# A change to a kernel

A Trainium2 kernel in raw Bass for eight cores. Each change is traced through the code before it is run; then its result is given, and at the end why.

## The inputs

From the reference program:

~~~python
D_MODEL = 1024
BATCH = 8
SEQ = 2048
DEPTH = 1
CHUNK = 64
N_META = 16
Q_BLOCK = 128
D_MIX = D_MODEL
D_POOL = D_MIX // 2
POOL_WINDOWS = (2, 4, 8, 16)
N_POOL_GROUPS = len(POOL_WINDOWS)
POOL_GROUP = D_POOL // N_POOL_GROUPS
N_HEADS = 4
QK_NOPE = 128
QK_ROPE = 64
V_HEAD = 128
D_ATTN = N_HEADS * V_HEAD
Q_LORA = 256
KV_LORA = 128
ROPE_THETA = 10000.0
EPS = 1e-6
SPLIT_POINTS = (D_POOL, 2 * D_POOL, 2 * D_POOL + Q_LORA,
                2 * D_POOL + Q_LORA + KV_LORA,
                2 * D_POOL + Q_LORA + KV_LORA + QK_ROPE)
D_IN = 2 * D_POOL + Q_LORA + KV_LORA + QK_ROPE + D_ATTN
def setup_inputs(seed: int = 0) -> dict:
    key = jax.random.key(seed)
    ks = jax.random.split(key, 16)
    f32 = jnp.float32
    def nrm(k, shape, scale):
        return jax.random.normal(k, shape, f32) * scale
    return {
        "x": nrm(ks[0], (BATCH, SEQ, D_MODEL), 1.0),
        "meta_tokens": nrm(ks[1], (N_META, D_MODEL), 1.0),
        "norm_g": 1.0 + nrm(ks[2], (DEPTH, D_MODEL), 0.02),
        "w_in": nrm(ks[3], (DEPTH, D_MODEL, D_IN), D_MODEL ** -0.5),
        "q_norm_g": 1.0 + nrm(ks[4], (DEPTH, Q_LORA), 0.02),
        "w_q_b": nrm(ks[5], (DEPTH, Q_LORA, N_HEADS * (QK_NOPE + QK_ROPE)), Q_LORA ** -0.5),
        "kv_norm_g": 1.0 + nrm(ks[6], (DEPTH, KV_LORA), 0.02),
        "w_kv_b": nrm(ks[7], (DEPTH, KV_LORA, N_HEADS * (QK_NOPE + V_HEAD)), KV_LORA ** -0.5),
        "pool_w": nrm(ks[8], (DEPTH, N_POOL_GROUPS, POOL_GROUP, POOL_GROUP), POOL_GROUP ** -0.5),
        "pool_scale": 1.0 + nrm(ks[9], (DEPTH, D_POOL), 0.02),
        "w_out": nrm(ks[10], (DEPTH, D_MIX, D_MODEL), D_MIX ** -0.5),
        "final_norm_g": 1.0 + nrm(ks[11], (D_MODEL,), 0.02),
    }
~~~

## The kernel

This version passes the check below. Parts that the changes do not touch are left out, as marked.

~~~python
import numpy as np
from contextlib import ExitStack
import concourse.bass as bass
import concourse.mybir as mybir
from concourse.bass_utils import run_bass_kernel_spmd
F32 = mybir.dt.float32
BF16 = mybir.dt.bfloat16
AF = mybir.ActivationFunctionType
ALU = mybir.AluOpType
D = 1024
NMETA = 16
EPS = 1e-6
SCALE = float((128 + 64) ** -0.5)
WIN = (2, 4, 8, 16)
NP = 8
NT = 16
NB = 3
def rows_of(t):
# ... lines 19 to 54 stand in the diff
    a, b = 2 * p + 1, 2 * p + 2
# ... lines 56 to 62 stand in the diff
def project(p):
    out = []
    for k, at in PROJECT.items():
# ... lines 66 to 85 stand in the diff
            beside += latents(p + AHEAD)
        steps = attention_steps(p)
# ... lines 88 to 90 left out
        done, at, due = 0, 0, []
        for i, st in enumerate(steps):
# ... lines 93 to 101 left out
            while len(due) > (3 if due[0][2] == 0 else 2):
                ev.append(("pv", due[0]))
                if due[0][2] == 2 * p + 1:
                    ev.append(("ao",) + due[0][:2])
                due.pop(0)
# ... lines 107 to 113 stand in the diff
        assert mine == sorted(mine), k
    at = {e: i for i, e in enumerate(ev)}
    for p in range(NP):
# ... lines 117 to 127 stand in the diff
    assert at["lat", 0] < at["pim",] < at["pi", 0, 0]
    return ev
def build_nc(S):
    assert S == 128 * NT
    L = S + NMETA
    PAD = 48
    LK = PAD + L + 64
    nc = bass.Bass("TRN2", target_bir_lowering=False)
    def din(name, shape):
        return nc.dram_tensor(name, list(shape), F32, kind="ExternalInput").ap()
# ... lines 138 to 157 left out
    step_no = {}
    for e in plan:
        if e[0] == "sc":
            step_no[e[1]] = len(step_no)
    ring, fills = {}, [0] * 8
    for e in plan:
# ... lines 164 to 173 stand in the diff
            ring["scores",] = tuple(fills)
    early = ring["scores",]
# ... lines 176 to 186 left out
    with ExitStack() as es:
        def sem(name):
            return es.enter_context(nc.semaphore(name))
        banks = [es.enter_context(nc.psum_tensor("bank%d" % i, [128, 512], F32)) for i in range(8)]
        sbank, obank, gbank = banks[0:3], banks[3:5], banks[5:8] + banks[0:5]
        def unit_bf(b):
            return gbank[b][:].bitcast(BF16).rearrange("p (c m) -> p c m", c=8)
        lo = [(nc.sbuf_base + 63) // 64 * 64]
        def sb(name, shape, dt, at=None):
            size = (int(np.prod(shape[1:])) * mybir.dt.size(dt) + 63) // 64 * 64
            off = lo[0] if at is None else at
            if at is None:
                lo[0] += size
                assert lo[0] <= nc.sbuf_top, (name, lo[0], nc.sbuf_top)
            return nc.alloc_sbuf_tensor_at(name, list(shape), dt, offset=off)
        wlat = sb("wlat", (128, 8, 448), BF16)
        wag = sb("wag", (128, 8, 512), BF16)
        wpi = sb("wpi", (128, 8, 512), BF16)
        wpg = sb("wpg", (128, 8, 512), BF16)
# ... lines 206 to 208 left out
        wv = sb("wv", (128, 4, 128), BF16)
        wp = sb("wp", (128, 4, 128), BF16)
        ident = sb("ident", (128, 128), BF16)
# ... lines 212 to 214 left out
        psc = sb("psc", (128, 4), F32)
        cst = sb("cst", (128, 4), F32)
# ... lines 217 to 241 stand in the diff
        tb = sb("tb", (128, 3, 272), F32)
        pld = sb("pld", (128, 4, 256), BF16)
        poT = [sb("poT%d" % i, (128, 4, 256), BF16) for i in range(2)]
# ... lines 245 to 251 stand in the diff
        grow = sb("grow", (1, D + 384), F32, at=y_at + 4096)
        junk = sb("junk", (128, D), BF16, at=tcs_at)
# ... lines 254 to 266 left out
        filled = [sem("filled%d" % b) for b in range(8)]
        emptied = [sem("emptied%d" % b) for b in range(8)]
        s_cst, s_kz, s_ones, s_pz, s_hot = sem("s_cst"), sem("s_kz"), sem("s_ones"), sem("s_pz"), sem("s_hot")
        s_ident, s_orow, s_gfin, s_kab = sem("s_ident"), sem("s_orow"), sem("s_gfin"), sem("s_kab")
        s_sq, s_ms, s_rstd, s_xs = sem("s_sq"), sem("s_ms"), sem("s_rstd"), sem("s_xs")
        s_lms, s_lrs, s_cn = sem("s_lms"), sem("s_lrs"), sem("s_cn")
# ... lines 273 to 287 stand in the diff
            return slice(128 * m, 128 * m + 128)
        def edge(p):
            return slice(192 + 256 * p, 320 + 256 * p)
        def head_no(p, hp, h):
            return 4 * p + 2 * hp + h
        def o_ap(p, hp, h, i, lo_, hi_):
            return obank[h][:, 130 * i + lo_:130 * i + hi_]
        def s_bank(st):
            return sbank[step_no[st] % 3]
        def p_of(st):
            return pTb[step_no[st] % 4]
        def pe(e):
            seen = set()
            def first(what):
                if what in seen:
                    return False
                seen.add(what)
                return True
            def after(key):
                b, n = ring[key]
                e.wait_ge(emptied[b], n)
            for ev in plan:
# ... lines 310 to 328 left out
                elif kind == "xtr":
                    t = ev[1]
                    M = rows_of(t)[0]
# ... lines 332 to 338 left out
                elif kind == "lat":
                    t = ev[1]
                    M = rows_of(t)[0]
# ... lines 342 to 349 left out
                    ins.then_inc(filled[b], 1)
                elif kind == "ctr":
# ... lines 352 to 358 stand in the diff
                elif kind == "wa":
                    c = ev[1]
# ... lines 361 to 379 left out
                elif kind == "qr":
# ... lines 381 to 385 left out
                    for half in range(2):
                        for c in range(2):
# ... lines 388 to 411 stand in the diff
                    for g in range(4):
                        for c in range(8):
# ... lines 414 to 429 stand in the diff
                    if first("wp"):
                        e.wait_ge(d_wp, 16)
                    e.wait_ge(s_pld, 4 * p + 2 * k + 2)
                    for g in range(2):
                        ins = e.matmul(bank[:, 256 * g:256 * g + 256], lhsT=wp[:, 2 * k + g, :],
                                       rhs=pld[:, 2 * k + g, :], start=True, stop=True)
# ... lines 436 to 446 stand in the diff
                    if first("wo"):
                        e.wait_ge(d_wo, 64)
                    if first(("pool", p)):
                        after(("pm", p, 0))
# ... lines 451 to 457 stand in the diff
                    ins.then_inc(filled[b], 1)
# ... lines 459 to 469 stand in the diff
                    i, hf = ev[1:]
# ... lines 471 to 479 stand in the diff
                                 stop=False, skip_group_check=True)
                elif kind == "add":
# ... lines 482 to 488 stand in the diff
                                       skip_group_check=True)
                    ins.then_inc(filled[b], 1)
                elif kind == "sc":
                    p, hp, m = st = ev[1]
                    i = step_no[st]
                    if first(("q", p, hp)):
                        after(("qa", p, hp))
# ... lines 496 to 544 stand in the diff
            e.dma_start(out=xt[1][:, :], in_=x_d[0:128, :]).then_inc(d_xt[1], 16)
            for ev in plan:
                kind = ev[0]
                if kind in ON_PE:
                    b, n = ring[ev]
                    bank = gbank[b]
# ... lines 551 to 560 left out
                elif kind == "sq":
                    t = ev[1]
                    M = rows_of(t)[0]
# ... lines 564 to 568 left out
                elif kind == "xtr":
                    t = ev[1]
                    M = rows_of(t)[0]
                    e.wait_ge(filled[b], n)
                    e.activation(out=xn_of(t), in_=unit_bf(b)[:, :, 0:M], func=AF.Copy).then_inc(emptied[b], 1)
                elif kind == "lat":
                    t = ev[1]
                    M = rows_of(t)[0]
# ... lines 577 to 585 left out
                    e.activation(out=sq[0:M, 256:384], in_=lraw[t % 2][0:M, 256:384], func=AF.Square,
                                 accum_out=stat[0:M, c0 + 1:c0 + 2]).then_inc(s_sq, 1)
                elif kind == "ctr":
                    t = ev[1]
                    M = rows_of(t)[0]
                    e.wait_ge(filled[b], n)
                    if t:
# ... lines 593 to 616 stand in the diff
                                 func=AF.Copy).then_inc(emptied[b], 1)
                elif kind == "pi":
                    p, k = ev[1:]
                    e.wait_ge(filled[b], n)
# ... lines 621 to 625 left out
                elif kind == "pg":
                    p, k = ev[1:]
                    e.wait_ge(filled[b], n)
                    if p:
                        b2, n2 = ring["pm", p - 1, k]
# ... lines 631 to 655 left out
                elif kind == "add":
                    i, hf = ev[1:]
# ... lines 658 to 663 left out
                elif kind == "last":
                    i = ev[1]
                    j = NT - 2 + i
                    e.wait_ge(s_gain, i + 1)
                    e.wait_ge(s_ors, j + 1)
                    e.activation(out=xt[i][:, 0:512], in_=xt[i][:, 0:512], func=AF.Copy,
                                 scale=stat[:, SB3 + 2 * j + 1:SB3 + 2 * j + 2]).then_inc(s_la, 1)
# ... lines 671 to 682 stand in the diff
                    b, n = ring[ev]
                    bank = gbank[b]
                if kind == "xs":
                    t = ev[1]
                    M = rows_of(t)[0]
                    if t == 0:
                        for k in range(2):
                            b2, n2 = ring["gb", k]
                            e.wait_ge(emptied[b2], n2)
                    if t >= 3:
                        b2, n2 = ring["xtr", t - 3]
# ... lines 694 to 698 left out
                elif kind == "cn":
                    t = ev[1]
                    M = rows_of(t)[0]
# ... lines 702 to 716 left out
                    if t >= 2:
                        b2, n2 = ring["ctr", t - 2]
                        e.wait_ge(filled[b2], n2)
                    e.tensor_tensor(out=kab[0:M].rearrange("q a h r -> q a (h r)"),
                                    in0=raw[:, 384:448].unsqueeze(1).broadcast_to([M, 2, 64]),
                                    in1=table.rearrange("q (a r) -> q a r", a=2), op=ALU.mult).then_inc(s_kab, 1)
                    e.wait_ge(s_lrs, t + 1)
                    e.scalar_tensor_tensor(out=cn[t % 2][0:M, 0:256], in0=raw[:, 0:256],
                                           scalar=stat[0:M, c0 + 2:c0 + 3], in1=gqkv[0:M, 0:256],
# ... lines 726 to 739 stand in the diff
                    e.tensor_copy(out=wabs[:, c], in_=bank[:, 0:512].rearrange("q (h d) -> q h d", h=4)).then_inc(
                        emptied[b], 1)
# ... lines 742 to 754 stand in the diff
                        e.wait_ge(s_oss, sums_of[ev])
# ... lines 756 to 773 stand in the diff
                        if p == 0:
                            b2, n2 = ring["pim",]
                            e.wait_ge(emptied[b2], n2)
                        for i in range(2):
                            b2, n2 = ring["pi", p, i]
                            e.wait_ge(emptied[b2], n2)
# ... lines 780 to 805 left out
                elif kind == "pm":
                    p, k = ev[1:]
                    b2, n2 = ring["pg", p, k]
# ... lines 809 to 811 left out
                    e.wait_ge(filled[b], n)
# ... lines 813 to 816 left out
                    ins.then_inc(emptied[b], 1)
# ... lines 818 to 848 stand in the diff
                    yj = y[j % 3][:, 512 * hf:512 * hf + 512]
                    if hf == 0:
                        e.wait_ge(d_y[j % 3], 16 * (j // 3 + 1))
                    e.wait_ge(filled[b], n)
                    e.tensor_tensor(out=yj, in0=bank[:, 0:512], in1=yj, op=ALU.add).then_inc(emptied[b], 1)
# ... lines 854 to 860 stand in the diff
                    b, n = ring["lop", i, hf]
                    half = xt[i][:, 512 * hf:512 * hf + 512]
                    e.wait_ge(filled[b], n)
                    e.tensor_tensor(out=half, in0=gbank[b][:, 0:512], in1=half, op=ALU.add).then_inc(emptied[b], 1)
# ... lines 865 to 899 left out
        def pool(e):
# ... lines 901 to 911 left out
            e.memset(cst[:, 1:2], 128 * EPS).then_inc(s_cst, 1)
# ... lines 913 to 921 stand in the diff
                if kind == "sq":
# ... lines 923 to 947 left out
                elif kind == "lat":
                    t = ev[1]
                    c0 = SB2 + 4 * t
                    M = rows_of(t)[0]
# ... lines 952 to 972 left out
        def sync(e):
            def x_load(t):
                M = rows_of(t)[0]
# ... lines 976 to 1036 left out
def make_inputs(inputs, S=2048):
    f = lambda a: np.ascontiguousarray(np.asarray(a, dtype=np.float32))
    L = S + NMETA
    half = 32
# ... lines 1041 to 1054 left out
    shared = {
# ... lines 1056 to 1067 left out
                                   np.asarray(inputs["kv_norm_g"][0])]).reshape(1, D + 384)),
        "p_scale": f(np.asarray(inputs["pool_scale"][0]).reshape(4, 128).T),
# ... lines 1070 to 1076 stand in the diff
    for b in range(x.shape[0]):
        m = dict(shared)
# ... lines 1079 to 1090 left out
~~~

## The check

Each version is built for the chip and then run in the instruction-level simulator with its race detector on. The run must end, and the outputs must be finite and agree with the reference within bounds. A version can fail by a data race, a semaphore race, a deadlock, NaN or inf, wrong values, a read of memory that it has not written, or a refusal by the build. The simulator fills memory that was never written with NaN and refuses most reads of bytes that still belong to an earlier tile.

## Change 1, to the kernel above

~~~diff
--- before.py
+++ after.py
@@ -19,36 +19,41 @@
     return (NMETA, 0) if t == 0 else (128, NMETA + 128 * (t - 1))
 def attention_steps(p):
     return [(p, hp, m) for hp in range(2) for m in range(2 * p + 2)]
-ON_PE = ("gb", "xtr", "lat", "ctr", "wa", "qa", "qr", "v", "ga", "pim", "pi", "pg", "pm", "ot", "op", "lot", "lop")
-AHEAD = 2
+ON_PE = ("gb", "xtr", "lat", "ctr", "wa", "qa", "qr", "ga", "pim", "pi", "pg", "pm", "ot", "vp", "op", "lot", "lop")
+AHEAD = 3
+HEAD = 3
+XR = AHEAD + 1
+LAST_BANKS = (("lot", 1), ("vp", NP - 1, 1), ("lop", 1, 1))
 LATENT = {
     "xtr0": 0.03, "sq0": 0.08, "sq1": 0.081, "xtr1": 0.17, "lat0": 0.27, "lat1": 0.28, "xs0": 0.32, "cn0": 0.34,
-    "cn1": 0.37, "ctr0": 0.43, "xs1": 0.46, "ctr1": 0.52, "qa1": 0.57, "v1": 0.62, "qa0": 0.67, "v0": 0.72, "v2":
-    0.77, "qr0": 0.92, "qr1": 0.95}
+    "cn1": 0.37, "ctr0": 0.43, "xs1": 0.46, "ctr1": 0.52, "qa0": 0.57, "qa1": 0.67, "qr0": 0.82, "qr1": 0.95}
 POOLING = {
     "pi0": 0.03, "pi1": 0.07, "win0": 0.171, "win1": 0.21, "mean0": 0.28, "win2": 0.31, "win3": 0.35, "pm0": 0.48,
     "mean1": 0.75, "pm1": 0.84}
 PROJECT = {
-    "ot": 0.17, "op00": 0.19, "op01": 0.38, "ssq0": 0.53, "op10": 0.56, "op11": 0.64, "fin0": 0.92, "ssq1": 0.96,
-    "fin1": 0.97}
+    "ot": 0.12, "vp0": 0.15, "vp1": 0.17, "op00": 0.21, "op01": 0.38, "ssq0": 0.53, "op10": 0.56, "op11": 0.64, "fin0":
+    0.92, "ssq1": 0.96, "fin1": 0.97}
 EARLY = """
     xs0 gb1 gb0 sq0 xs1 gb2 sq1 rot0 sq2 xtr0 load0 xs2 cn0 xtr1 lat0 xtr2 xs3 cn1 cn2 sq3 load1 lat1 rot1 lat2
-    ctr0 sq4 wa0 sq5 xs4 xtr3 ctr1 load2 ctr2 wa1 load3 lat3 qr00 qr01 xs5 sq6 xtr4 v02 load4 v00 xs6 lat4 qa00
-    xtr5 xtr6 lat5 cn3 ctr3 ga01 ctr4 cn4 ga11 lat6 cn5 sq7 cn6 qa11 qa10 qa01 ctr5 v12 qr10 ga10 ctr6 ga00 sq8
-    pg00 xs7 qr11 v20 load6 qr20 qr21 v01 v21 qa20 v11 pg01 sq9 sc000 pim pi00 pi01 xs8 xs9 win00 xtr7 sc001 sc010
-    pv000 xtr8 lat7 pv001 sc011 lat8 sc100 win01 win02 win03 ao00 pv010 pv011 mean00 pi10 sc101 ctr7 cn7 mean01
-    pi11 sc102 pv100 ao01 ctr8 cn8 qa21 sc103 pm00 v30 sc110 ot0 qa30 v31 y pv101 win10 v10 pm01 sc111 load5 qa31
-    pv102 qr30 pv103 win11 op000 v22 mean10 pg11 win12 op001 pg10 ao10 v32 op010 pv110 sq10 sc112 win13 pm10
-    mean11 op011 ssq0 qr31 pm11 ssq1 fin0 xs10 sc113 fin1 pv111"""
+    ctr0 sq4 wa0 sq5 xs4 xtr3 ctr1 ctr2 wa1 lat3 qr00 qa00 sc000 sc001 xs5 sq6 xtr4 pv000 qa01 cn3 xs6 qr01 lat4
+    ctr3 pv001 sc010 cn4 sc011 ao00 ctr4 xtr5 pv010 load2 xtr6 sq7 qa10 qr10 pv011 lat5 sc100 ao01 xs7 sc101 cn5
+    lat6 pv100 sc102 qa11 pv101 ctr5 sc103 pv102 qr11 cn6 sq8 sc110 pv103 ctr6 ao10 sc111 xtr7 xs8 pv110 sc112
+    qa20 pv111 sc113 qr20 lat7 pv112 xtr8 load3 sc200 cn7 sc201 qa21 pv113 ao11 lat8 pv200 sc202 ctr7 pv201 sc203
+    qr21 load4 cn8 pv202 sc204 ctr8 pv203 sc205 qa30 ga00 pv204 sc210 qr30 pv205 ao20 sc211 ga01 qa31 sc212 pv210
+    qr31 sc213 pv211 ga10 pv212 sc214 ga11 pv213 sc215 sq9 xs9 pg00 ot0 pg01 y vp00 load6 vp01 sq10 xs10 pim pi00
+    pi01 load5 win00 ga20 win01 win02 win03 pi10 mean00 pi11 mean01 xtr9 pm00 pm01 pg10 pg11 ot1 xtr10 win10 win11
+    vp10 win12 vp11 lat9 win13 lat10 mean10 cn9 mean11 cn10 op000 ctr9 sq11 xs11 ctr10 pm10 pm11 op001 qa40 qa41
+    op010 ssq0 fin0 op011 sq12 xs12 ssq1 qr40 qr41 fin1 op100 ga21 xtr11 op101 pg20 xtr12 op110 ssq2 lat11 fin2
+    op111 cn11 lat12 pg21 ssq3 pi20 cn12 ctr11 pi21 fin3 ctr12 win20 sq13 sq14 xs13 xs14 qa50 win21 qa51 win22
+    qr50 win23 mean20 mean21 qr51 pm20 pm21"""
 HOT = {
-    ("xtr", 0): 6, ("lat", 2): 2, ("wa", 1): 2, ("lat", 1): 2, ("v", 1, 0): 2, ("wa", 0): 10, ("ga", 1, 0): 2,
-    ("ctr", 1): 6, ("xtr", 2): 4, ("ctr", 0): 2, ("lat", 5): 2, ("xtr", 1): 6, ("ga", 0, 1): 2, ("qr", 0, 1): 6}
+    ("xtr", 0): 6, ("xtr", 1): 6, ("xtr", 2): 4, ("lat", 1): 2}
 def event_of(name):
     kind = name.rstrip("0123456789")
     digits = name[len(kind):]
     if kind in ("sc", "pv"):
         return kind, tuple(int(d) for d in digits)
-    if kind in ("qa", "qr", "v", "ga", "pi", "pg", "win", "mean", "pm", "ao", "op"):
+    if kind in ("qa", "qr", "ga", "pi", "pg", "win", "mean", "pm", "ao", "vp", "op"):
         return (kind,) + tuple(int(d) for d in digits)
     return (kind, int(digits)) if digits else (kind,)
 def latents(p):
@@ -56,7 +61,7 @@
     what = {"sq0": ("sq", a + 2), "sq1": ("sq", b + 2), "xs0": ("xs", a + 2), "xs1": ("xs", b + 2),
             "xtr0": ("xtr", a), "xtr1": ("xtr", b), "lat0": ("lat", a), "lat1": ("lat", b), "cn0": ("cn", a),
             "cn1": ("cn", b), "ctr0": ("ctr", a), "ctr1": ("ctr", b), "qr0": ("qr", p, 0), "qr1": ("qr", p, 1),
-            "qa0": ("qa", p, 0), "qa1": ("qa", p, 1), "v0": ("v", p, 0), "v1": ("v", p, 1), "v2": ("v", p, 2)}
+            "qa0": ("qa", p, 0), "qa1": ("qa", p, 1)}
     return [(at, what[k]) for k, at in LATENT.items() if what[k][0] not in ("sq", "xs") or what[k][1] <= NT]
 def pooling(p):
     return [(at, (k[:-1], p, int(k[-1]))) for k, at in POOLING.items()]
@@ -66,20 +71,22 @@
         at = {"ssq1": 0.7, "fin0": 0.75, "fin1": 0.84}.get(k, at) if p == NP - 2 else at
         if k == "ot":
             out.append((at, ("ot", p)))
+        elif k[:2] == "vp":
+            out.append((at, ("vp", p, int(k[2]))))
         elif k[:2] == "op":
             out.append((at, ("op", p, int(k[2]), int(k[3]))))
         else:
             out.append((at, (k[:-1], 2 * p + int(k[-1]))))
     return out
 def columns(e):
-    return {"xtr": 1024, "lat": 3584, "ctr": 512, "wa": 512, "qa": 1024, "qr": 1024, "v": 512, "ga": 4096, "pim": 1800,
+    return {"xtr": 1024, "lat": 3584, "ctr": 640, "wa": 512, "qa": 1024, "qr": 1024, "vp": 512, "ga": 4096, "pim": 1800,
             "pi": 4096, "pg": 4096, "pm": 512, "ot": 1024, "op": 4096, "sc": 1024, "pv": 516}.get(e[0], 0)
 def in_order(entries):
     return [e for _, e in sorted(entries, key=lambda x: x[0])]
 def schedule():
     ev = [event_of(name) for name in EARLY.split()]
-    late = [("pv", (1, 1, 2)), ("pv", (1, 1, 3)), ("ao", 1, 1)]
-    for p in range(2, NP):
+    late = [("pv", (HEAD - 1, 1, 2 * HEAD - 2)), ("pv", (HEAD - 1, 1, 2 * HEAD - 1)), ("ao", HEAD - 1, 1)]
+    for p in range(HEAD, NP):
         ev += [("ga", p, 0)] + late + [("ga", p, 1), ("pg", p, 0), ("pg", p, 1)]
         beside = pooling(p) + project(p - 1)
         if p + AHEAD < NP:
@@ -107,7 +114,8 @@
         ev += fill[at:]
         late = [("pv", st) for st in due] + [("ao", p, 1)]
     ev.insert(ev.index(("sc", steps[-3])), ("lot", 0))
-    ev += [("lop", 0, 0)] + late + [("lop", 0, 1), ("lop", 1, 0), ("lot", 1), ("lop", 1, 1)]
+    ev.insert(ev.index(("sc", steps[-1])), ("vp", NP - 1, 0))
+    ev += [("lop", 0, 0)] + late + [("lop", 0, 1), ("lot", 1), ("lop", 1, 0), ("vp", NP - 1, 1), ("lop", 1, 1)]
     ev += [("add", i, hf) for i in range(2) for hf in range(2)] + [("last", 0), ("last", 1)]
     for k in ("sq", "xs", "xtr", "lat", "cn", "ctr", "qr", "win", "mean", "pm", "ssq", "fin", "op", "sc", "pv", "ao"):
         mine = [e for e in ev if e[0] == k]
@@ -117,11 +125,15 @@
         for e in [("ga", p, 0), ("ga", p, 1), ("pi", p, 0), ("pg", p, 0)]:
             assert at["lat", 2 * p + 2] < at[e], e
         assert at["pi", p, 0] < at["pi", p, 1] < at["win", p, 0]
-        if p + 3 < NP:
+        assert max(at["ga", p, 0], at["ga", p, 1]) < min(at["vp", p, 0], at["vp", p, 1])
+        if p + 1 < NP:
+            assert at["ot", p] < at["vp", p, 0] < at["vp", p, 1] < at["op", p, 0, 0]
+            assert p < 2 or at["vp", p - 2, 1] < at["ot", p]
+        if p + XR < NP:
             for k in ("ga", "pi", "pg"):
-                assert max(at[k, p, 0], at[k, p, 1]) < at["xtr", 2 * p + 7], k
-            assert at["sc", (p, 1, 2 * p + 1)] < min(at["qa", p + 3, 0], at["qa", p + 3, 1], at["qr", p + 3, 0])
-            assert at["pv", (p, 1, 2 * p + 1)] < at["v", p + 3, 2]
+                assert max(at[k, p, 0], at[k, p, 1]) < at["xtr", 2 * (p + XR) + 1], k
+            assert at["pv", (p, 1, 2 * p + 1)] < at["cn", 2 * (p + XR) + 1]
+            assert at["sc", (p, 1, 2 * p + 1)] < min(at["qa", p + XR, 0], at["qa", p + XR, 1], at["qr", p + XR, 0])
         if p + 2 < NP:
             for k in ("qa", "qr"):
                 assert max(at[k, p, 0], at[k, p, 1]) < at["ctr", 2 * p + 5], k
@@ -164,10 +176,8 @@
         if e[0] in ON_PE:
             assert e not in ring, e
             b = len(ring) % (NB if ("scores",) in ring else 8)
-            if e == ("lop", 1, 1):
-                b = NB + len(step_no) % 3
-            elif e == ("lot", 1):
-                b = NB + (len(step_no) + 1) % 3
+            if e in LAST_BANKS:
+                b = NB + (len(step_no) + LAST_BANKS.index(e)) % 3
             fills[b] += 1
             ring[e] = (b, fills[b])
         elif e[0] == "sc" and ("scores",) not in ring:
@@ -217,25 +227,25 @@
         stat = sb("stat", (128, 2 * (NT + 1) + 4 * (NT + 1) + 2 * NT + 4), F32)
         SB2, SB3 = 2 * (NT + 1), 6 * (NT + 1)
         SB4 = SB3 + 2 * NT
-        keys = sb("keys", (128, 2, LK), BF16)
-        Vaug = sb("Vaug", (128, NT, 4, 130), BF16)
-        Vedge = sb("Vedge", (128, AHEAD + 1, 4, 130), BF16)
+        keys = sb("keys", (128, 3, LK), BF16)
+        vals = sb("vals", (128, NT, 130), BF16)
+        evals = sb("evals", (128, XR, 130), BF16)
         xt = [sb("xt%d" % i, (128, D), F32) for i in range(3)]
         xs = [sb("xs%d" % i, (128, D), BF16) for i in range(3)]
         sq = sb("sq", (128, D), BF16)
         xm = sb("xm", (128, 8, NMETA), BF16)
-        xnT = [sb("xnT%d" % i, (128, 8, 256), BF16) for i in range(3)]
-        cn = [sb("cn%d" % i, (128, 512), BF16) for i in range(2)]
+        xnT = [sb("xnT%d" % i, (128, 8, 256), BF16) for i in range(XR)]
+        cn = [sb("cn%d" % i, (128, 640), BF16) for i in range(2)]
         lraw = [sb("lraw%d" % i, (128, 448), F32) for i in range(2)]
         kab = sb("kab", (128, 2, 2, 32), F32)
         cqT = [sb("cqT%d" % i, (128, 2, 256), BF16) for i in range(2)]
-        qa = [sb("qa%d" % i, (128, 2, 2, 256), BF16) for i in range(AHEAD + 1)]
+        qa = [sb("qa%d" % i, (128, 2, 2, 256), BF16) for i in range(XR)]
         rot = [sb("rot%d" % i, (128, 768), F32) for i in range(2)]
         tcs_at = lo[0]
         tcs = sb("tcs", (128, 2, 256), F32)
         ident_f = sb("ident_f", (128, 130), F32, at=tcs_at)
-        qr = [sb("qr%d" % i, (128, 2, 512), BF16) for i in range(AHEAD + 1)]
-        sga = [sb("sga%d" % i, (128, 2, 512), F32) for i in range(2)]
+        qr = [sb("qr%d" % i, (128, 2, 256), BF16) for i in range(XR)]
+        sga = [sb("sga%d" % i, (128, 4, 256), F32) for i in range(2)]
         pin = sb("pin", (128, 4, 272), F32)
         sgp = sb("sgp", (128, 4, 256), F32)
         ta = sb("ta", (128, 4, 272), F32)
@@ -245,7 +255,8 @@
         pTb = [sb("pTb%d" % i, (128, 512), BF16) for i in range(4)]
         pTd = [sb("pTd%d" % i, (128, 2, 2, 128), BF16) for i in range(2)]
         rden = sb("rden", (128, 8), F32)
-        ao = [sb("ao%d" % i, (128, 2, 512), BF16) for i in range(2)]
+        ao = [sb("ao%d" % i, (128, 2, 512), BF16) for i in range(3)]
+        oT = [sb("oT%d" % i, (128, 4, 256), BF16) for i in range(2)]
         aoT = [sb("aoT%d" % i, (128, 4, 256), BF16) for i in range(2)]
         y_at = lo[0]
         y = [sb("y%d" % i, (128, D), F32) for i in range(3)]
@@ -273,15 +284,15 @@
         s_qr, s_win, s_pld, s_halo = sem("s_qr"), sem("s_win"), sem("s_pld"), sem("s_halo")
         s_sc, s_ex, s_pv, s_rd, s_ao = sem("s_sc"), sem("s_ex"), sem("s_pv"), sem("s_rd"), sem("s_ao")
         s_oss, s_oms, s_ors, s_fin = sem("s_oss"), sem("s_oms"), sem("s_ors"), sem("s_fin")
-        s_qz, s_half, s_gain, s_la, s_lv, d_last = sem("s_qz"), sem("s_half"), sem("s_gain"), sem("s_la"), sem("s_lv"), sem("d_last")
+        s_cz, s_ckv, s_cv, s_half, s_gain, s_la, s_lv, d_last = sem("s_cz"), sem("s_ckv"), sem("s_cv"), sem("s_half"), sem("s_gain"), sem("s_la"), sem("s_lv"), sem("d_last")
         def xn_of(t):
             if t == 0:
                 return xm[:, :, :]
             i = (t - 1) % 2
-            return xnT[(t - 1) // 2 % 3][:, :, 128 * i:128 * i + 128]
+            return xnT[(t - 1) // 2 % XR][:, :, 128 * i:128 * i + 128]
         def key_place(t):
             if t == 0:
-                return keys[:, :, PAD:64]
+                return keys[:, :, 0:NMETA]
             lo_ = 64 + 256 * ((t - 1) // 2) + 64 * ((t - 1) % 2)
             return keys[:, :, lo_:lo_ + 256].rearrange("q b (s k) -> q b s k", s=2)[:, :, :, 0:64]
         def key_block(m):
@@ -352,7 +363,9 @@
                     t = ev[1]
                     M = rows_of(t)[0]
                     e.wait_ge(s_cn, t + 1)
-                    for k in range(4):
+                    if first("cn zeros"):
+                        e.wait_ge(s_cz, 3)
+                    for k in range(5):
                         ins = e.transpose(out=unit_bf(b)[:, k, 0:M], in_=cn[t % 2][0:M, 128 * k:128 * k + 128],
                                           identity=ident[0:M, 0:M])
                     ins.then_inc(filled[b], 1)
@@ -388,24 +401,6 @@
                             ins = e.matmul(bank[:, 256 * half:256 * half + 256], lhsT=wqr[:, c, hp, half, :],
                                            rhs=cqT[p % 2][:, c, :], start=(c == 0), stop=(c == 1))
                     ins.then_inc(filled[b], 1)
-                elif kind == "v":
-                    p, k = ev[1:]
-                    if first("wv"):
-                        e.wait_ge(d_wv, 16)
-                    after(("ctr", 2 * p + 1))
-                    if k:
-                        after(("ctr", 2 * p + 2))
-                    which = key_block(2 * p + k) if k < 2 else edge(p)
-                    e.matmul(bank[:, 0:512], lhsT=keys[:, 0, which], rhs=wv[:].rearrange("q h d -> q (h d)"),
-                             start=True, stop=True).then_inc(filled[b], 1)
-                elif kind == "ga":
-                    p, i = ev[1:]
-                    if first("wag"):
-                        e.wait_ge(d_wag, 32)
-                    for c in range(8):
-                        ins = e.matmul(bank[:, 0:512], lhsT=xn_of(2 * p + 1 + i)[:, c, :], rhs=wag[:, c, :],
-                                       start=(c == 0), stop=(c == 7))
-                    ins.then_inc(filled[b], 1)
                 elif kind == "pim":
                     if first("wpi"):
                         e.wait_ge(d_wpi, 32)
@@ -414,16 +409,16 @@
                             ins = e.matmul(bank[:, 16 * g:16 * g + 16], lhsT=wpi[:, c, 128 * g:128 * g + 128],
                                            rhs=xm[:, c, :], start=(c == 0), stop=(c == 7))
                     ins.then_inc(filled[b], 1)
-                elif kind in ("pi", "pg"):
+                elif kind in ("pi", "pg", "ga"):
                     p, k = ev[1:]
-                    w, d = (wpi, d_wpi) if kind == "pi" else (wpg, d_wpg)
+                    w, d = {"pi": (wpi, d_wpi), "pg": (wpg, d_wpg), "ga": (wag, d_wag)}[kind]
                     if first("w" + kind):
                         e.wait_ge(d, 32)
                     for g in range(2):
                         for c in range(8):
                             ins = e.matmul(bank[:, 256 * g:256 * g + 256],
                                            lhsT=w[:, c, 128 * (2 * k + g):128 * (2 * k + g) + 128],
-                                           rhs=xnT[p % 3][:, c, :], start=(c == 0), stop=(c == 7))
+                                           rhs=xnT[p % XR][:, c, :], start=(c == 0), stop=(c == 7))
                     ins.then_inc(filled[b], 1)
                 elif kind == "pm":
                     p, k = ev[1:]
@@ -436,11 +431,22 @@
                     ins.then_inc(filled[b], 1)
                 elif kind == "ot":
                     p = ev[1]
-                    e.wait_ge(s_ao, 8 * (p + 1))
+                    e.wait_ge(s_ao, 4 * (p + 1))
                     for h in range(4):
                         for i in range(2):
                             ins = e.transpose(out=unit_bf(b)[:, 2 * h + i, :],
-                                              in_=ao[p % 2][:, i, 128 * h:128 * h + 128], identity=ident[:])
+                                              in_=ao[p % 3][:, i, 128 * h:128 * h + 128], identity=ident[:])
+                    ins.then_inc(filled[b], 1)
+                elif kind == "vp":
+                    p, hp = ev[1:]
+                    if first("wv"):
+                        e.wait_ge(d_wv, 16)
+                    if ev in LAST_BANKS:
+                        e.wait_ge(s_ex, len(step_no))
+                    after(("ot", p) if p < NP - 1 else ("lot", hp))
+                    for g in range(2):
+                        ins = e.matmul(bank[:, 256 * g:256 * g + 256], lhsT=wv[:, 2 * hp + g, :],
+                                       rhs=oT[p % 2][:, 2 * hp + g, :], start=True, stop=True)
                     ins.then_inc(filled[b], 1)
                 elif kind == "op":
                     p, i, hf = ev[1:]
@@ -451,7 +457,8 @@
                         after(("pm", p, 1))
                     for c in range(8):
                         if c == 4 and first(("attn", p)):
-                            after(("ot", p))
+                            after(("vp", p, 0))
+                            after(("vp", p, 1))
                         src = (poT[p % 2][:, c] if c < 4 else aoT[p % 2][:, c - 4])[:, 128 * i:128 * i + 128]
                         ins = e.matmul(bank[:, 0:512], lhsT=src, rhs=wo[:, c, 512 * hf:512 * hf + 512],
                                        start=(c == 0), stop=(c == 7))
@@ -459,11 +466,11 @@
                 elif kind == "lot":
                     hp = ev[1]
                     if hp:
-                        e.wait_ge(s_ex, len(step_no) - 1)
-                    e.wait_ge(s_ao, 8 * (NP - 1) + 4 * hp + 4)
+                        e.wait_ge(s_ex, len(step_no))
+                    e.wait_ge(s_ao, 4 * (NP - 1) + 2 * hp + 2)
                     for k in range(4):
                         ins = e.transpose(out=unit_bf(b)[:, k, :],
-                                          in_=ao[(NP - 1) % 2][:, k % 2, 128 * (2 * hp + k // 2):128 * (2 * hp + k // 2) + 128],
+                                          in_=ao[(NP - 1) % 3][:, k % 2, 128 * (2 * hp + k // 2):128 * (2 * hp + k // 2) + 128],
                                           identity=ident[:])
                     ins.then_inc(filled[b], 1)
                 elif kind == "lop":
@@ -471,9 +478,9 @@
                     if first(("pool", NP - 1)):
                         after(("pm", NP - 1, 0))
                         after(("pm", NP - 1, 1))
-                        after(("lot", 0))
-                    if (i, hf) == (1, 1):
-                        e.wait_ge(s_ex, len(step_no) - 2)
+                        after(("vp", NP - 1, 0))
+                    if ev in LAST_BANKS:
+                        e.wait_ge(s_ex, len(step_no))
                     for c in range(6):
                         src = (poT[(NP - 1) % 2][:, c] if c < 4 else aoT[(NP - 1) % 2][:, c - 4])[:, 128 * i:128 * i + 128]
                         e.matmul(bank[:, 0:512], lhsT=src, rhs=wo[:, c, 512 * hf:512 * hf + 512], start=(c == 0),
@@ -482,7 +489,7 @@
                     i, hf = ev[1:]
                     b, n = ring["lop", i, hf]
                     if first("last heads"):
-                        after(("lot", 1))
+                        after(("vp", NP - 1, 1))
                     for c in (6, 7):
                         ins = e.matmul(gbank[b][:, 0:512], lhsT=aoT[(NP - 1) % 2][:, c - 4, 128 * i:128 * i + 128],
                                        rhs=wo[:, c, 512 * hf:512 * hf + 512], start=False, stop=(c == 7),
@@ -496,49 +503,50 @@
                         e.wait_ge(s_qr, 2 * p + hp + 1)
                     if first("pads"):
                         e.wait_ge(s_kz, 1)
-                        e.wait_ge(s_qz, AHEAD + 1)
                     if i >= 3:
                         e.wait_ge(s_ex, i - 2)
                     elif early[NB + i]:
                         e.wait_ge(emptied[NB + i], early[NB + i])
                     if m <= 2 * p:
-                        parts = [(slice(0, 512), key_block(m), lambda q: q)]
+                        parts = [(0, 256, key_block(m), lambda q: q)]
                     else:
-                        parts = [(slice(0, 256), key_block(m), lambda q: q[:, :, 128:256]),
-                                 (slice(256, 512), edge(p),
-                                  lambda q: q.rearrange("q h (s t) -> q h s t", s=2)[:, :, :, 64:128])]
-                    for half, q in ((0, qa[p % 3][:, hp]), (1, qr[p % 3][:, hp].rearrange("q (h t) -> q h t", h=2))):
-                        for k, (cols, which, of) in enumerate(parts):
-                            ins = e.matmul(s_bank(st)[:, cols], lhsT=keys[:, half, which], rhs=of(q),
-                                           start=(half == 0 and k == 0), stop=(half == 1), skip_group_check=True)
+                        parts = [(0, 128, key_block(m), lambda q: q[:, :, 128:256]),
+                                 (256, 128, edge(p), lambda q: q.rearrange("q h (s t) -> q h s t", s=2)[:, :, :, 64:128])]
+                    for k, (c0, w, which, of) in enumerate(parts):
+                        e.matmul(s_bank(st)[:, c0:c0 + 2 * w], lhsT=keys[:, 0, which], rhs=of(qa[p % XR][:, hp]), start=(k == 0),
+                                 stop=False, skip_group_check=True)
+                    for h in range(2):
+                        for c0, w, which, of in parts:
+                            ins = e.matmul(s_bank(st)[:, c0 + w * h:c0 + w * h + w], lhsT=keys[:, 1 + h, which],
+                                           rhs=of(qr[p % XR][:, hp:hp + 1]), start=False, stop=True,
+                                           skip_group_check=True)
                     ins.then_inc(s_sc, 1)
                 elif kind == "pv":
                     p, hp, m = st = ev[1]
                     if first("ones"):
                         e.wait_ge(s_ones, 3)
-                    if m == 2 * p and hp == 0:
-                        for k in range(3):
-                            after(("v", p, k))
+                    if m >= 2 * p and hp == 0:
+                        e.wait_ge(s_cv, m + 2)
                     e.wait_ge(s_ex, step_no[st] + 1)
                     pt = p_of(st)
                     for h in range(2):
                         hd = head_no(p, hp, h)
                         if m == 0 and hd >= 2:
-                            e.wait_ge(s_ao, 2 * (hd - 1))
+                            e.wait_ge(s_ao, hd - 1)
                         elif m == 0 and early[6 + h]:
                             e.wait_ge(emptied[6 + h], early[6 + h])
                         if m <= 2 * p:
                             for i in range(2):
                                 ins = e.matmul(o_ap(p, hp, h, i, 0, 129),
                                                lhsT=pt[:, 256 * h + 128 * i:256 * h + 128 * i + 128],
-                                               rhs=Vaug[:, m, 2 * hp + h, 0:129],
+                                               rhs=vals[:, m, 0:129],
                                                start=(m == 0 and i == 0), stop=False, skip_group_check=True)
                         else:
                             e.matmul(o_ap(p, hp, h, 1, 0, 129), lhsT=pt[:, 128 * h:128 * h + 128],
-                                     rhs=Vaug[:, m, 2 * hp + h, 0:129], start=False, stop=False, skip_group_check=True)
+                                     rhs=vals[:, m, 0:129], start=False, stop=False, skip_group_check=True)
                             for i in range(2):
                                 ins = e.matmul(o_ap(p, hp, h, i, 0, 129), lhsT=pTd[edge_no[st] % 2][:, h, i, :],
-                                               rhs=Vedge[:, p % 3, 2 * hp + h, 0:129], start=False, stop=True,
+                                               rhs=evals[:, p % XR, 0:129], start=False, stop=True,
                                                skip_group_check=True)
                     ins.then_inc(s_pv, 1)
         def act(e):
@@ -593,24 +601,19 @@
                         i = (t - 1) % 2
                         e.activation(out=cqT[(t - 1) // 2 % 2][:, :, 128 * i:128 * i + 128], in_=unit_bf(b)[:, 0:2, :],
                                      func=AF.Copy)
-                    new = unit_bf(b)[:, 2:4, 0:M]
+                    new = unit_bf(b)[:, 2:5, 0:M]
                     if t:
                         new = new.rearrange("q b (s k) -> q b s k", s=2)
                     e.activation(out=key_place(t), in_=new, func=AF.Copy).then_inc(emptied[b], 1)
-                elif kind == "v" and ev[2] < 2:
-                    p, k = ev[1:]
-                    e.wait_ge(filled[b], n)
-                    if p == 0:
-                        e.wait_ge(s_ones, 3)
-                    e.activation(out=Vaug[:, 2 * p + k, :, 0:128],
-                                 in_=bank[:, 0:512].rearrange("q (h d) -> q h d", h=4),
-                                 func=AF.Copy).then_inc(emptied[b], 1)
                 elif kind == "ga":
-                    p, i = ev[1:]
+                    p, hp = ev[1:]
                     e.wait_ge(filled[b], n)
                     if p >= 2:
-                        e.wait_ge(s_ao, 8 * (p - 1))
-                    e.activation(out=sga[p % 2][:, i, :], in_=bank[:, 0:512], func=AF.Silu).then_inc(emptied[b], 1)
+                        b2, n2 = ring["vp", p - 2, hp]
+                        e.wait_ge(emptied[b2], n2)
+                    e.activation(out=sga[p % 2][:, 2 * hp:2 * hp + 2, :],
+                                 in_=bank[:, 0:512].rearrange("q (g t) -> q g t", g=2),
+                                 func=AF.Silu).then_inc(emptied[b], 1)
                 elif kind == "pim":
                     e.wait_ge(filled[b], n)
                     e.activation(out=pin[:, :, 0:16], in_=bank[:, 0:64].rearrange("q (g t) -> q g t", g=4),
@@ -671,12 +674,11 @@
         def dve(e):
             e.memset(ones_row[:, :], 1.0).then_inc(s_orow, 1)
             e.memset(hot[:, :], 0.0).then_inc(s_hot, 1)
-            e.memset(Vaug[:, 1:NT, :, 128:130], 1.0).then_inc(s_ones, 1)
-            e.memset(Vedge[:, :, :, 128:130], 1.0).then_inc(s_ones, 1)
+            e.memset(vals[:, 1:NT, 128:130], 1.0).then_inc(s_ones, 1)
+            e.memset(evals[:, :, 128:130], 1.0).then_inc(s_ones, 1)
             e.wait_ge(d_ident, 16)
             e.tensor_copy(out=ident[:], in_=ident_f[:, 0:128]).then_inc(s_ident, 1)
-            e.tensor_copy(out=Vaug[:, 0, :, 128:130],
-                          in_=ident_f[:, 128:130].unsqueeze(1).broadcast_to([128, 4, 2])).then_inc(s_ones, 1)
+            e.tensor_copy(out=vals[:, 0, 128:130], in_=ident_f[:, 128:130]).then_inc(s_ones, 1)
             for ev in plan:
                 kind = ev[0]
                 if kind in ON_PE:
@@ -726,14 +728,26 @@
                                            op0=ALU.mult, op1=ALU.mult)
                     e.scalar_tensor_tensor(out=cn[t % 2][0:M, 256:384], in0=raw[:, 256:384],
                                            scalar=stat[0:M, c0 + 3:c0 + 4], in1=gqkv[0:M, 256:384],
-                                           op0=ALU.mult, op1=ALU.mult)
-                    twice = cn[t % 2][0:M, 384:512].rearrange("q (c h r) -> q c h r", c=2, h=2)
+                                           op0=ALU.mult, op1=ALU.mult).then_inc(s_ckv, 1)
+                    twice = cn[t % 2][0:M, 384:640].rearrange("q (c h r) -> q c h r", c=4, h=2)[:, 0:4:3]
                     e.wait_ge(s_kab, t + 1)
                     for h in range(2):
                         ins = e.tensor_tensor(out=twice[:, :, h, :],
                                               in0=kab[0:M, 0, h, :].unsqueeze(1).broadcast_to([M, 2, 32]),
                                               in1=kab[0:M, 1, 1 - h, :].unsqueeze(1).broadcast_to([M, 2, 32]), op=ALU.add)
                     ins.then_inc(s_cn, 1)
+                    e.wait_ge(s_ckv, t + 1)
+                    new = cn[t % 2][:, 256:384]
+                    if t == 0:
+                        e.wait_ge(s_cz, 1)
+                        e.tensor_copy(out=vals[0:NMETA, 0, 0:128], in_=new[0:NMETA, :]).then_inc(s_cv, 1)
+                        continue
+                    if p >= XR and not i:
+                        e.wait_ge(s_pv, step_no[p - XR, 1, 2 * (p - XR) + 1] + 1)
+                    r = 64 - 64 * i
+                    for c in range(2 if t < NT else 1):
+                        e.tensor_copy(out=vals[r:r + 64, 2 * p + i + c, 0:128], in_=new[64 * c:64 * c + 64, :])
+                    e.tensor_copy(out=evals[64 * i:64 * i + 64, p % XR, 0:128], in_=new[64:128, :]).then_inc(s_cv, 1)
                 elif kind == "wa":
                     c = ev[1]
                     e.wait_ge(filled[b], n)
@@ -742,13 +756,11 @@
                 elif kind == "qa":
                     p, hp = ev[1:]
                     e.wait_ge(filled[b], n)
-                    e.tensor_copy(out=qa[p % 3][:, hp].rearrange("q h t -> q (h t)"), in_=bank[:, 0:512]).then_inc(
+                    e.tensor_copy(out=qa[p % XR][:, hp].rearrange("q h t -> q (h t)"), in_=bank[:, 0:512]).then_inc(
                         emptied[b], 1)
                 elif kind == "qr":
                     p, hp = ev[1:]
                     e.wait_ge(filled[b], n)
-                    if p == 0 and hp == 0:
-                        e.wait_ge(s_qz, AHEAD + 1)
                     if p or hp:
                         e.wait_ge(s_qr, 2 * p + hp)
                     if sums_of[ev]:
@@ -756,18 +768,8 @@
                     e.tensor_tensor(out=tcs[:].rearrange("q s t -> q (s t)"), in0=bank[:, 0:512],
                                     in1=rot[p % 2][:, 0:512], op=ALU.mult).then_inc(emptied[b], 1)
                     e.wait_ge(emptied[b], n)
-                    for h in range(2):
-                        r = slice(64 * h, 64 * h + 64)
-                        ins = e.tensor_tensor(out=qr[p % 3][r, hp, 256 * h:256 * h + 256], in0=tcs[r, 0, :],
-                                              in1=tcs[r, 1, :], op=ALU.add)
-                    ins.then_inc(s_qr, 1)
-                elif kind == "v" and ev[2] == 2:
-                    p = ev[1]
-                    e.wait_ge(filled[b], n)
-                    if p == 0:
-                        e.wait_ge(s_ones, 3)
-                    e.tensor_copy(out=Vedge[:, p % 3, :, 0:128],
-                                  in_=bank[:, 0:512].rearrange("q (h d) -> q h d", h=4)).then_inc(emptied[b], 1)
+                    e.tensor_tensor(out=qr[p % XR][:, hp, :], in0=tcs[:, 0, :], in1=tcs[:, 1, :],
+                                    op=ALU.add).then_inc(s_qr, 1)
                 elif kind == "win":
                     p, k = ev[1:]
                     if k == 0:
@@ -818,31 +820,38 @@
                 elif kind == "ao":
                     p, hp = ev[1:]
                     e.wait_ge(s_pv, step_no[p, hp, 2 * p + 1] + 1)
-                    if hp == 0:
-                        for i in range(2):
-                            b2, n2 = ring["ga", p, i]
-                            e.wait_ge(emptied[b2], n2)
-                        if p >= 2:
-                            b2, n2 = ring["ot", p - 2]
-                            e.wait_ge(filled[b2], n2)
+                    if hp == 0 and p >= 3:
+                        b2, n2 = ring["ot", p - 3]
+                        e.wait_ge(filled[b2], n2)
                     for h in range(2):
                         hd = head_no(p, hp, h)
                         r0 = 2 * (hd % 4)
                         if hd >= 4:
-                            e.wait_ge(s_ao, 2 * (hd - 3))
-                        den = obank[h][:, 0:260].rearrange("q (i d) -> q i d", i=2)[:, :, 128]
-                        e.reciprocal(out=rden[:, r0:r0 + 2], in_=den).then_inc(s_rd, 1)
+                            e.wait_ge(s_ao, hd - 3)
+                        o = obank[h][:, 0:260].rearrange("q (i d) -> q i d", i=2)
+                        e.reciprocal(out=rden[:, r0:r0 + 2], in_=o[:, :, 128]).then_inc(s_rd, 1)
                         e.wait_ge(s_rd, hd + 1)
-                        for i in range(2):
-                            c0 = 128 * (2 * hp + h)
-                            e.scalar_tensor_tensor(out=ao[p % 2][:, i, c0:c0 + 128], in0=o_ap(p, hp, h, i, 0, 128),
-                                                   scalar=rden[:, r0 + i:r0 + i + 1], in1=sga[p % 2][:, i, c0:c0 + 128],
-                                                   op0=ALU.mult, op1=ALU.mult).then_inc(s_ao, 1)
+                        c0 = 128 * (2 * hp + h)
+                        e.tensor_tensor(out=ao[p % 3][:, :, c0:c0 + 128], in0=o[:, :, 0:128],
+                                        in1=rden[:, r0:r0 + 2].unsqueeze(2).broadcast_to([128, 2, 128]),
+                                        op=ALU.mult).then_inc(s_ao, 1)
                 elif kind == "ot":
                     p = ev[1]
                     e.wait_ge(filled[b], n)
-                    e.tensor_copy(out=aoT[p % 2][:].rearrange("q h t -> q (h t)"),
+                    e.tensor_copy(out=oT[p % 2][:].rearrange("q h t -> q (h t)"),
                                   in_=unit_bf(b).rearrange("q c m -> q (c m)")).then_inc(emptied[b], 1)
+                elif kind == "vp":
+                    p, hp = ev[1:]
+                    b2, n2 = ring["ga", p, hp]
+                    e.wait_ge(emptied[b2], n2)
+                    if p >= 2:
+                        b2, n2 = ring["op", p - 2, 1, 1]
+                        e.wait_ge(filled[b2], n2)
+                    e.wait_ge(filled[b], n)
+                    e.tensor_tensor(out=aoT[p % 2][:, 2 * hp:2 * hp + 2, :].rearrange("q h t -> q (h t)"),
+                                    in0=bank[:, 0:512],
+                                    in1=sga[p % 2][:, 2 * hp:2 * hp + 2, :].rearrange("q h t -> q (h t)"),
+                                    op=ALU.mult).then_inc(emptied[b], 1)
                 elif kind == "op":
                     p, i, hf = ev[1:]
                     j = 2 * p + i
@@ -854,7 +863,7 @@
                 elif kind == "lot":
                     hp = ev[1]
                     e.wait_ge(filled[b], n)
-                    e.tensor_copy(out=aoT[(NP - 1) % 2][:, 2 * hp:2 * hp + 2, :].rearrange("q h t -> q (h t)"),
+                    e.tensor_copy(out=oT[(NP - 1) % 2][:, 2 * hp:2 * hp + 2, :].rearrange("q h t -> q (h t)"),
                                   in_=unit_bf(b)[:, 0:4, :].rearrange("q c m -> q (c m)")).then_inc(emptied[b], 1)
                 elif kind == "add":
                     i, hf = ev[1:]
@@ -913,9 +922,10 @@
             e.memset(cst[:, 2:4], -0.5).then_inc(s_cst, 1)
             for q, done in ((0, d_wlat), (1, d_wlat2)):
                 e.dma_start(out=wlat[:, 4 * q:4 * q + 4, :], in_=wlat_d[:, 4 * q:4 * q + 4, :]).then_inc(done, 16)
-            e.memset(keys[:, :, 0:PAD], 0.0).then_inc(s_kz, 1)
-            for x in qr:
-                e.memset(x[:], 0.0).then_inc(s_qz, 1)
+            e.memset(keys[:, :, NMETA:64], 0.0).then_inc(s_kz, 1)
+            e.memset(vals[:, 0, 0:128], 0.0).then_inc(s_cz, 1)
+            for x in cn:
+                e.memset(x[:, 448:576], 0.0).then_inc(s_cz, 1)
             e.wait_ge(s_cst, 3)
             for ev in plan:
                 kind = ev[0]
@@ -1070,7 +1080,7 @@
         "g_fin": f(np.broadcast_to(np.asarray(inputs["final_norm_g"]).reshape(1, D), (128, D))),
         "rot_t": f(np.concatenate([cos_f, sin_f, by_row], axis=2)),
         "rotm_t": f(tok[:NMETA]),
-        "ident": f(np.concatenate([np.eye(128), np.tile(np.arange(128)[:, None] >= 48, (1, 2))], axis=1)),
+        "ident": f(np.concatenate([np.eye(128), np.tile(((np.arange(128) < 16) | (np.arange(128) >= 64))[:, None], (1, 2))], axis=1)),
     }
     x = np.asarray(inputs["x"], dtype=np.float32)
     maps = []
~~~

### Trace

1. The hunks in diff order:
 - Schedule tables: `v` goes and `vp` comes, `AHEAD = 3`, `XR = 4`, `HEAD = 3`, with a new `EARLY`, `HOT` and tail.
 - Bank ring: `LAST_BANKS` diverts three fills to `NB + ...`.
 - SBUF: `keys` gets 3 planes; `vals`/`evals` replace `Vaug`/`Vedge`; `xnT`, `qa`, `qr` rings become 4; `cn` is 640 wide; `ao` has 3 buffers; `oT` is new.
 - Semaphores: `s_qz` out; `s_cz`, `s_ckv`, `s_cv` in; `s_ao` counts one per head.
 - PE: `ctr` makes 5 transposes, `ga` is transposed, and `vp`, `op`, `lot`, `lop`, `sc`, `pv` change.
 - ACT: `ctr` copies 3 planes and `ga` changes. DVE: `cn` copies values; `qr`, `ao`, `ot`, `vp` change.
 - Pool memsets and the `ident` indicator columns change.

2. Space. Bytes per partition: `keys` +4352, `Vaug` to `vals` 16640 to 4160 (-12480), `Vedge` to `evals` 3120 to 1040 (-2080), `xnT` +4096, `cn` +512, `qa` +2048, `qr` -2048, `ao` +2048, `oT` +4096. The net is about +544. The total cannot be formed from the printed lines, and the growth is small.

3. Do the two rope planes match the packed `qr`? `twice` takes groups 0 and 3 of `cn[...][384:640]`, which are columns 384:448 and 576:640; Pool zeroes 448:576. Transposed plane 1 has rope in rows 0:64, plane 2 in rows 64:128, and `keys[:, 1 + h, ...]` pairs them with head h's rows of `qr`. PE waits `s_cz` 3 before reading those zeros. This closes.

4. Score writes. The full step writes 0:512 and then two 256-wide rope pieces. The diagonal step writes 0:256 and 256:512, then pieces at 0, 256, 128, 384. Only the first has `start`; it clears the bits of the whole bank, so the second part overwrites and the rope parts add, as the Trainium skill's PSUM page states. This closes.

5. Do value rows agree with the key layout? For t=1 (i=0), r=64: chunk 0 goes to `vals[64:128, 0]` and chunk 1 to `vals[64:128, 1]`. For t=2 (i=1), r=0: chunk 0 goes to `vals[0:64, 1]` and chunk 1 to `vals[0:64, 2]`. `key_place` puts them at 64, 192, 128 and 256, the same rows. At t=16 only m=15 is written. The meta rows 0:16 match the new indicator, and rows 16:64 of block 0 are zeroed under `s_cz`. The names `p`, `i` used there would be set in left-out lines.

6. `pv` waits `s_cv >= m + 2`: m=2p needs t=2p+1, count 2p+2; m=2p+1 needs t=2p+2, count 2p+3. The copies read `cn` after `s_ckv >= t + 1`. The `evals` slot waits for the last `pv` of p-4. These close.

7. Removed `v` waited on `ctr`. Scores still follow `qa` and `qr`, whose waits on `cqT` lie in left-out lines; ACT writes `cqT` before the `keys` copy that increments `emptied`. No failure can be shown there.

8. `s_ao`: one increment per head gives 4(p+1) for `ot`, and hd-1 for reuse of an output bank last used by head hd-2. `lot` waits 30 and 32. `ao` waits `ot` p-3 for its three slots. All agree.

9. `ga`, `ot`, `vp`: `sga[p % 2]` is rewritten after `vp` p-2 is emptied; in `EARLY`, `vp01` stands before `ga20`. `oT[p % 2]` is rewritten after `ot` p fills, which PE issues after `vp` p-2. `aoT` waits `op` p-2 filled. The `vp` multiply has one PSUM and one SBUF input, so it is legal.

10. The last banks. `step_no` has 4·36 = 144 entries, so `lot` 1, `vp` 7,1 and `lop` 1,1 get banks 3, 4, 5, the score banks. Each waits `s_ex` 144, so every exponential has finished with them. No conflict with scores remains.

11. What do the diverted fills do to the other fills? The rule is `b = len(ring) % NB`, and every event, diverted or not, then runs `ring[e] = (b, fills[b])`, so `len(ring)` grows for diverted ones too. The new tail on PE is `lop 0,0`, late `pv`/`ao`, `lop 0,1`, `lot 1`, `lop 1,0`, `vp 7,1`, `lop 1,1`. In this tail only ON_PE events extend the ring.
 With length x at `lop 0,0`: `lop 0,0` takes x%3; `lop 0,1` takes (x+1)%3; `lot 1` is diverted at x+2; `lop 1,0` is at x+3 and takes x%3. So `lop 1,0` gets the very bank of `lop 0,0`. In the old tail `lop 1,0` stood before `lot 1` and took (x+2)%3.

12. When is `lop 0,0`'s bank released? `lop` issues six matmuls with `stop=False` and no increment. The PE `add` event finishes the sum and does `ins.then_inc(filled[b], 1)`. DVE `add` waits `filled[b]` n and only then increments `emptied[b]`. All `add` events come after `lop 1,1` in the plan, hence behind `lop 1,0` on PE's queue.
 The ring wait before a PE fill is in left-out lines 310-328. The counted pairs `filled`/`emptied` give the fill its predecessor's release, n-1. For `lop 1,0` that release is DVE's `add 0,0`, which needs PE's `add 0,0`, which is behind `lop 1,0`. PE waits for ever.

13. Could another event empty it? Between the two fills the printed tail has only `pv`, `ao`, `lop 0,1` and `lot 1`; none increments `emptied` of bank x%3. If the unseen line did not wait, `lop 1,0` with `start=(c == 0)` would overwrite the partial sum of `lop 0,0` and values would be wrong instead. With a ring reused throughout by counts, the wait is the natural reading. The cycle does not depend on timing.

14. Ranking: the bank shared by `lop 0,0` and `lop 1,0` is certain on every schedule and stops PE near the end. The value layout, counts and ring depths traced above hold. The forecast is a hang: PE at `lop 1,0`, DVE at its first `add` that lacks `filled`, with wrong values as the lesser alternative.

Verdict before the run: it deadlocks (chance of passing: 4 in 100).

### Result

The version deadlocked.

~~~text
DeadlockException: Deadlock detected!
simulate(): machine quiescent with 5 timeline(s) still parked — deadlock:
  Core 0: DVE waits for PE, PE waits for DVE.
  Core 0: DVE is stuck at I-5637 (EventSemaphore, just before kernel.py:851): filled4 (Sem131) is 2 and must be >= 3. PE I-3678 (Matmult, kernel.py:448) would add 1, but comes 11 instructions after I-3667, where PE is stuck.
  Core 0: PE is stuck at I-3667 (EventSemaphore, just before kernel.py:486): emptied1 (Sem136) is 65 and must be >= 66. DVE I-5640 (TensorTensor, kernel.py:873) would add 1, but comes 3 instructions after I-5637, where DVE is stuck; 1 more instruction would add to it.
  Core 0: ACT is stuck at I-4571 (EventSemaphore, just before kernel.py:665): emptied1 (Sem136) is 65 and must be >= 66. DVE I-5640 (TensorTensor, kernel.py:873) would add 1, but comes 3 instructions after I-5637, where DVE is stuck; 1 more instruction would add to it.
  Core 0: SP is stuck at I-5996 (EventSemaphore, just before kernel.py:1034): s_la (Sem177) is 0 and must be >= 1. ACT I-4584 (Activation, kernel.py:672) would add 1, but comes 13 instructions after I-4571, where ACT is stuck; 1 more instruction would add to it.
  Core 0: PL is stuck at I-5880 (EventSemaphore, just before kernel.py:981): s_oms (Sem169) is 14 and must be >= 15. DVE I-5648 (TensorScalarPtr, kernel.py:878) would add 1, but comes 11 instructions after I-5637, where DVE is stuck; 1 more instruction would add to it.
~~~

## Trying a fix

Steps 11 and 12 found it: PE I-3667 is `lop` 1,0 awaiting `emptied1` 66, which DVE I-5640, `add` 0,0, supplies behind its `vp` 7,1 wait for `filled4` 3. Three consecutive ring fills must hold the open `lop` sums; moving only `lop` 1,0 before `lot` 1 supplies that.

~~~diff
--- before.py
+++ after.py
@@ -116,5 +116,5 @@
     ev.insert(ev.index(("sc", steps[-3])), ("lot", 0))
     ev.insert(ev.index(("sc", steps[-1])), ("vp", NP - 1, 0))
-    ev += [("lop", 0, 0)] + late + [("lop", 0, 1), ("lot", 1), ("lop", 1, 0), ("vp", NP - 1, 1), ("lop", 1, 1)]
+    ev += [("lop", 0, 0)] + late + [("lop", 0, 1), ("lop", 1, 0), ("lot", 1), ("lop", 1, 1), ("vp", NP - 1, 1)]
     ev += [("add", i, hf) for i in range(2) for hf in range(2)] + [("last", 0), ("last", 1)]
     for k in ("sq", "xs", "xtr", "lat", "cn", "ctr", "qr", "win", "mean", "pm", "ssq", "fin", "op", "sc", "pv", "ao"):
~~~

The three ring `lop` fills now take banks 1, 2 and 0. Bank 0 last held `vp` 7,0, which DVE empties without needing an `add`. `lop` 1,1 keeps bank 5 and its `s_ex` 144 wait, and takes the place between `lot` 1 and `vp` 7,1, so PE still has work there. Fill totals and space are unchanged. The remaining risk is a race or wrong value in the end of the tail, which the first run never reached. Chance of passing: 88 in 100.

The patched version passed the check.

The run confirms this order in the simulator; it was not run on a chip. The patch cures the fault. It gives up having `lop` 1,0 beside the `lot` 1 copy; `lop` 1,1 goes there. "moving only `lop` 1,0": the patch also swaps `lop` 1,1 and `vp` 7,1, a swap untested alone. "Fill totals" are unchanged only in sum: `lop` 1,0 moves one fill from bank 1 to bank 0. That bank 0 last held `vp` 7,0 guesses at left-out lines. The ring index line still counts diverted fills.

## Why change 1 failed

The deciding rule comes from `b = len(ring) % ...`: a diverted fill still advances the ring. Before the change, `lop 1,0` preceded the tail's diverted fills and took (x+2) % 3, so three banks held three open sums.

A chip would hang too: "Debugging Trainium Hangs" of the Trainium skill names an unsatisfiable set of semaphore waits as a usual cause of a kernel hang, and this cycle does not depend on timing.

The trace in hindsight. Step 11 decided it, and step 12 followed it to the cycle; both recount correctly. One false place, step 14: "DVE at its first `add` that lacks `filled`". DVE stopped before any `add`, at the `vp 7,1` multiply.

Step 12 took the ring wait from left-out lines; the message confirms it. That removes step 13's alternative of overwritten sums. The message's bank for `vp 7,1` confirms step 10's middle bank.

Steps 5 and 7 rested on left-out lines (`p` and `i`, the `cqT` waits). The patched version passed the same check, which settles those and the unformed space total of step 2 for the simulator. No second fault showed.

To carry over. When events are reordered in a ring that numbers banks by list length while some entries are diverted, recount the bank of each fill after a diverted one, and check that the release of that bank's earlier fill does not need work that stands later on the waiting engine.
